# A change to a kernel

A Trainium2 kernel in raw Bass. Each change is traced through the code before it is run; then its result is given, and at the end why.

## The inputs

From the reference program:

~~~python
D_MODEL = 1024
BATCH = 1
SEQ = 512
DEPTH = 2
MEM_LEN = 256
HEAD_DIM = 64
DIFF_HEADS = 4
DIFF_QK = 32
DIFF_V = 2 * DIFF_QK
MLA_HEADS = 4
MLA_Q_RANK = 256
MLA_KV_RANK = 128
MLA_NOPE = 64
MLA_ROPE = 32
MLA_V = 64
SWA_Q_HEADS = 8
SWA_KV_HEADS = 2
SWA_GROUP = SWA_Q_HEADS // SWA_KV_HEADS
SWA_WINDOW = 128
D_MIX = DIFF_HEADS * DIFF_V + MLA_HEADS * MLA_V + SWA_Q_HEADS * HEAD_DIM
IN_SIZES = [DIFF_HEADS * 2 * DIFF_QK, DIFF_HEADS * 2 * DIFF_QK, DIFF_HEADS * DIFF_V,
            MLA_Q_RANK, MLA_KV_RANK, MLA_ROPE,
            SWA_Q_HEADS * HEAD_DIM, SWA_KV_HEADS * HEAD_DIM, SWA_KV_HEADS * HEAD_DIM]
D_IN = sum(IN_SIZES)
IN_SPLITS = [int(v) for v in np.cumsum(IN_SIZES)[:-1]]
X_HEADS = 4
X_HEAD_DIM = D_MODEL // X_HEADS
D_FF = -(-8 * D_MODEL // (3 * 256)) * 256
N_ALIBI = DIFF_HEADS + SWA_Q_HEADS
QBLK = 128
ROPE_THETA = 10000.0
EPS = 1e-6
N_MEM = 256
MIX_HALF = D_MODEL // 2
A_HEADS = 4
A_HEAD_DIM = MIX_HALF // A_HEADS
PAD_MULTIPLE = 2048
def setup_inputs(seed=0):
    out = dict(first_inputs(seed))
    for name, value in second_inputs(seed + 1).items():
        if name != "x":
            out[name + "_2"] = value
    return out
def setup_inputs(seed=0):
    import zlib
    import numpy as np
    out = dict(_drawn_inputs(seed))
    spreads = {}
    factors = {'diff_head_g': 2.928,
     'mla_q_norm_g': 8.0,
     'mla_kv_norm_g': 8.0,
     'g_x_pre': 3.226,
     'g_x_post': 2.923,
     'g_ffn_pre': 2.871,
     'g_ffn_post': 3.966,
     'mem_norm_g_2': 8.0,
     'mix_norm_g_2': 4.55,
     'xattn_norm_g_2': 8.0,
     'mlp_norm_g_2': 4.621,
     'ev_q_norm_g_2': 8.0,
     'ev_k_norm_g_2': 8.0,
     'ev_conv_b_2': 3.495,
     'ev_gate_a_b_2': 8.0,
     'ev_gate_x_b_2': 8.0,
     'od_scale_2': 4.84,
     'xa_q_norm_g_2': 8.0,
     'xa_k_norm_g_2': 8.0}
    for name, (base, spread) in spreads.items():
        noise = np.random.default_rng([zlib.crc32(name.encode()), seed]).standard_normal(out[name].shape)
        drawn = base * np.exp(spread * noise) if base else spread * noise
        out[name] = __import__('jax').numpy.asarray(drawn.astype(out[name].dtype))
    for name, factor in factors.items():
        out[name] = (out[name] * factor).astype(out[name].dtype)
    return out
~~~

## The kernel

This version passes the check below. Parts that the changes do not touch are left out, as marked.

~~~python
# ... lines 1 to 4 stand in the diff
F32 = mybir.dt.float32
F32R = mybir.dt.float32r
I32 = mybir.dt.int32
ACT = mybir.ActivationFunctionType
ALU = mybir.AluOpType
AX_X = mybir.AxisListType.X
P = 128
S = 512
TB = S // P
D = 1024
KD = D // P
DEPTH = 2
MEM = 256
MB = MEM // P
EPS = 1e-6
LOWEST = -3.0e38
MASKED = 1.0e30
DIFF_HEADS, DIFF_QK, DIFF_V = 4, 32, 64
MLA_HEADS, MLA_NOPE, MLA_ROPE, MLA_V = 4, 64, 32, 64
MLA_QK = MLA_NOPE + MLA_ROPE
MLA_Q_RANK, MLA_KV_RANK = 256, 128
SWA_HEADS, SWA_KV, SWA_D, SWA_W = 8, 2, 64, 128
N_ALIBI = DIFF_HEADS + SWA_HEADS
X_HEADS, X_D = 4, 256
# ... lines 29 to 37 left out
TILE = 1024
# ... lines 39 to 55 left out
class Product:
    def __init__(self, key, weights, layer, k, outs, src, data, leave, width=S, k0=0, src0=0, group=4, blocks=0, per=2,
# ... lines 58 to 62 left out
        self.half, self.after, self.made = more.get("half", 0), more.get("after"), more.get("made")
        self.tiles = []
        if blocks:
            self.n_out = blocks
            n = sum(w for _, w in outs)
            for c, kn in pieces(k, per):
                self.tiles.append(dict(c=c, kn=kn, cols=tuple(outs), m0=0, g=blocks, n=n, last=c + kn == k, group=0))
        else:
            self.n_out = len(outs)
            for gi, (m0, g) in enumerate(pieces(len(outs), group)):
                cols = tuple(c for o in outs[m0:m0 + g] for c in o)
                rows = TILE // (P * g)
                first = k % rows
                for c, kn in ([(0, first)] if first else []) + [(first + a, b) for a, b in pieces(k - first, rows)]:
                    self.tiles.append(dict(c=c, kn=kn, cols=cols, m0=m0, g=g, n=P * g, last=c + kn == k, group=gi))
        for tile in self.tiles:
            tile["product"] = self
    def bank_freed(self, m):
        if self.leave in ("add_x", "window"):
            return "x_new", (self.x_new, m + (self.half if self.leave == "window" else 0))
# ... lines 83 to 97 left out
class HeadNorm:
    def __init__(self, key, product, dst, heads, width, gain, scale, made):
        self.key, self.product, self.dst, self.heads, self.width = key, product, dst, heads, width
        self.gain, self.scale, self.made = gain, scale, made
        self.chunks = [c for h in heads for c in h]
class Schedule:
    def __init__(self):
        self.steps, self.tiles, self.bank, self.before = [], [], {}, {}
# ... lines 106 to 110 left out
        self.norm_of, self.mem_chunks, self.background, self.phases = {}, {}, [], 0
        self.mem_turn = []
    def step(self, *what):
        self.steps.append(what)
# ... lines 115 to 117 left out
    def take(self, what, freed, group=None):
        if group is None:
            group = range(6) if self.background else range(8)
# ... lines 121 to 128 left out
    def product(self, p, banks=None, cut=None, norm=None):
        for n, tile in enumerate(p.tiles):
            tile["i"] = len(self.tiles)
            self.tiles.append(tile)
# ... lines 133 to 136 left out
            for part in parts:
# ... lines 138 to 140 left out
                if tile["last"]:
                    if norm and part[0] == 0:
                        self.rows(norm)
# ... lines 144 to 146 left out
                yield n, part
    def run_product(self, p, norm=None, beside=None, banks=None, cut=None, after=None):
        n = 0
        if norm:
            first = p.tiles[3]
            cut = {3: [(0, 1), (1, first["g"] - 1)]}
        for n, part in self.product(p, banks, cut, norm):
            if norm and n == 2:
                self.roots(norm)
            if norm and n == 3 and part[0] == 0:
                continue
            if after:
                after(n, part)
            if beside:
                next(beside, None)
    def run(self, r, chunks, width, tok, rows, adders, gain=None, x=None):
        self.runs[r] = dict(width=width, tok=tok, rows=rows, gain=gain, x=x, chunks=chunks, previous=self.last_run,
                            adders=adders)
        self.last_run = r
        for c in range(1, chunks):
            b = self.square_turn % 2
            self.square_turn += 1
            self.square_slot[(r, c)] = (b, self.square_freed[b])
            self.square_freed[b] = self.added(r, c)
    def added(self, r, c):
        return ("added_p" if self.runs[r]["adders"][c] == "pool" else "added_v", (r, c))
    def pre_norm(self, r, gain, x):
        self.run(r, KD, S, "rstd_tok", "rstd", ["pool"] * 6 + ["dve"] * 2, gain, x)
        self.norm_of[x] = r
    def roots(self, r, group=None):
        self.take(("roots", r), ("rooted", ("roots", r)), group)
        self.root_before[r], self.last_root = self.last_root, r
        self.diagonal(r)
        self.step("roots", r)
# ... lines 181 to 185 left out
    def rows(self, r, group=None):
        self.take(("spread", r), ("rooted", ("rows", r)), group)
        self.step("rows", r)
    def post_norm(self, r, n, gain, x, x_new, after):
        self.roots(r)
# ... lines 191 to 201 left out
    def fill(self, n):
        while n > 0 and self.background:
            if next(self.background[0], "end") == "end":
                self.background.pop(0)
            else:
                n -= 1
    def fill_all(self):
        while self.background:
# ... lines 210 to 233 left out
        after = self.last_tile()
# ... lines 235 to 237 left out
    def mem_part(self, key, which, gain, c, dest):
        g = len(self.mem_turn)
        self.mem_turn.append((key, c))
        self.mem_chunks[(key, c)] = g
        self.step("mem_part", key, which, gain, c, dest)
    def mem_parts(self, key, which, gain, dest):
        self.step("mem_begin", key, which)
        yield
        for c in range(KD):
            self.mem_part(key, which, gain, c, dest)
            if c % 2:
                yield
    def mem_keys(self, key, which, l, data, banks):
        w = ("w_xkv", "xa_w_kv_2")[which]
        p = Product((key, "keys"), w, l, KD, chunk_columns(0, KD), key, data, "mem_k", MEM, group=2, made=which)
        for _ in self.product(p, banks):
            yield
        if which == 1:
            self.head_freed = [None] * 4
            for h in range(0, X_HEADS, 2):
                heads = [[2 * i, 2 * i + 1] for i in (h, h + 1)]
                yield from self.head_norm(HeadNorm((key, "norm", h), (key, "keys"), "kT", heads, MEM, ("xa_k_norm_g_2", 2 * l), 1.0,
                                                   "v_mem"), banks)
    def mem_values(self, key, which, l, half, data, banks):
        w = ("w_xkv", "xa_w_kv_2")[which]
        p = Product((key, "values", half), w, l, KD, ((D + MIX * half, MIX),), key, data, "mem_v", blocks=MB, made=which,
                    half=half)
        for _ in self.product(p, banks):
            yield
    def mem_job(self, key, which, l, gain, dest, halves, banks=(6, 7)):
        yield from self.mem_parts(key, which, gain, dest)
        yield from self.mem_keys(key, which, l, dest, banks)
        for half in range(halves):
            yield from self.mem_values(key, which, l, half, dest, banks)
    def head_norm(self, hn, banks=None):
        for c in hn.chunks:
# ... lines 274 to 276 left out
            self.head_freed[slot] = ("summed", ("roots", hn.key))
        self.step("head_square", hn)
        yield
        self.take(("roots", hn.key), ("rooted", ("roots", hn.key)), banks)
# ... lines 281 to 283 left out
        yield
# ... lines 285 to 289 left out
    def with_head_norms(self, p, norm, norms):
        followers, due = [], []
        def after(n, part):
# ... lines 293 to 296 left out
            if part[-1] in norms and p.tiles[n]["last"]:
                f = self.head_norm(norms[part[-1]])
                next(f)
                followers.append(f)
# ... lines 301 to 306 left out
def position_tables(s):
    s.step("pos_load")
    yield
    s.step("pos_split")
    yield
    s.step("pos_dist")
    yield
    s.step("pos_near")
    yield
    s.step("pos_angles")
def latents(s, l):
    s.step("lat_norm", l)
    yield
    for c in range(3):
        s.take(("lat", l, c), ("src_lo", (("lat", l), c)), (6, 7))
        s.step("lat_turn", l, c)
        yield
    waiting = []
    def heads(n):
        if n >= 0:
            s.take(("heads", l, n), ("turn_copy", ("heads", l, n)), (6, 7))
            s.step("heads", l, n)
    cut = {0: [(t, 1) for t in range(TB)]}
    q = Product(("q_up", l), "mla_w_q_up", l, 2, ((0, 384),), ("lat", l), "in", "q_up", blocks=TB)
    for n, part in s.product(q, (6, 7), cut):
        heads(part[0] - 1)
        yield
    kv = Product(("kv_up", l), "mla_w_kv_up", l, 1, ((0, 512),), ("lat", l), "in", "kv_up", src0=2, blocks=TB, per=1)
    for n, part in s.product(kv, (6, 7), cut):
# ... lines 336 to 361 stand in the diff
    for _ in beside:
        pass
    s.phase()
    s.step("lam", l)
    swa = Product(("swa", l), "w_in", l, KD, SWA_FEATURES, norm, "in", "mix_qk", group=2, norm=norm, half=len(DIFF_FEATURES))
    s.background.append(s.product(swa, (6, 7)))
    units = [dict(t=t, h=h, col=8 * t + 2 * h, turn=t, first=h == 0, finish=h == 3, width=S)
             for t in range(TB) for h in range(DIFF_HEADS)]
    s.attend(Attend(("diff_a", l), "diff", units, 2, ("left_v", (vals.key, TB - 1)), l), 5)
    s.fill_all()
    s.phase()
    lat = Product(("lat", l), "w_in", l, KD, MIX_LATENT, norm, "in", "lat", blocks=TB, norm=norm)
    s.run_product(lat)
    s.background.append(latents(s, l))
    units = [dict(t=t, h=h, col=8 * t + h, turn=t, first=h == 0, finish=h == 7, width=BANDS[t][1] * P)
             for t in range(TB) for j in range(SWA_HEADS // 2) for h in (j, j + 4)]
    s.attend(Attend(("swa_a", l), "swa", units, 2, ("left_v", (swa.key, len(SWA_FEATURES) - 1)), l, pair=2), 14)
# ... lines 379 to 387 stand in the diff
    mla = Attend(("mla_a", l), "mla", units, 2, ("turn_copy", ("heads", l, 2 * TB - 1)), l)
    s.attend(mla, steps)
    s.fill_all()
    turn = ("mix_o", l)
    s.turn_tokens(turn, range(KD), ("left_v", (mla.key, "finish", len(units) - 1)))
    s.phase()
    post, key = ("post", 1, l, "mix"), ("mem", 0, l, 1)
    s.run(post, KD, S, "rstd_tok", "rstd", ["dve"] * KD)
    out = Product(("w_out", l), "w_out", l, KD, chunk_columns(0, KD), turn, "in", "wide", gain=("g_mix_post", KD * l), post=post)
    s.run_product(out, None, s.mem_parts(key, 0, ("g_x_mem", KD * l), "mem"))
    s.background.append(s.mem_values(key, 0, l, 1, "mem", (6, 7)))
    s.fill(2)
    new, n = ("x", 1, l, "mix"), ("pre", 1, l, "x")
    s.post_norm(post, n, ("g_x_pre", KD * l), x, new, s.last_tile())
    return n, new
def add_to_x(s, p, n):
    for tile, part in s.product(p, cut={7: [(m, 1) for m in range(4)]}):
        i = s.last_tile()
        for c in {4: (0, 1), 5: (2, 3)}.get(tile, ()):
            s.step("chunk", n, c, i)
        if tile == 7:
            for c in {4: (4,), 5: (5,), 7: (6, 7)}.get(part[0], ()):
                s.step("chunk", n, c, i - 1 if c < 6 else i)
def cross(s, which, l, norm, x, next_gain, post_gain=None):
    w_q, w_o = (("w_xq", "w_xo"), ("xa_w_q_2", "xa_w_o_2"))[which]
    s.phase()
    q = Product(("xq", which, l), w_q, l, KD, chunk_columns(0, KD), norm, "in", "xq", norm=norm, made=which)
    ready = ("left_v", (q.key, KD - 1))
    if which == 0:
        s.run_product(q, norm)
    else:
# ... lines 419 to 421 left out
        after, followers = s.with_head_norms(q, norm, norms)
        s.run_product(q, norm, after=after)
        s.drain(followers)
        ready = ("left_v", (norms[7].key, KD - 1))
    units = [dict(t=t, h=h, col=X_HEADS * t + h, turn=X_HEADS * t + h, first=True, finish=True, width=MEM)
             for t in range(TB) for h in range(X_HEADS)]
    a = Attend(("cross_a", which, l), "cross", units, 2, ready, l, which)
    s.attend(a)
    turn = ("cross_o", which, l)
    s.turn_tokens(turn, range(KD), ("left_v", (a.key, "finish", len(units) - 1)))
    new, n = ("x", 1 + which, l, "cross"), ("pre", 1 + which, l, "ffn")
    if which == 0:
        post = ("post", 1, l, "cross")
        s.run(post, KD, S, "rstd_tok", "rstd", ["dve"] * KD)
        out = Product(("xo", which, l), w_o, l, KD, chunk_columns(0, KD), turn, "in", "wide", gain=(post_gain, KD * l), post=post)
        s.run_product(out)
        s.post_norm(post, n, (next_gain, KD * l), x, new, s.last_tile())
    else:
        s.pre_norm(n, (next_gain, KD * l), new)
        add_to_x(s, Product(("xo", which, l), w_o, l, KD, chunk_columns(0, KD), turn, "in", "add_x", x_old=x, x_new=new), n)
    return n, new
def ffn(s, l, norm, x, next_n, next_gain):
    s.phase()
    post = ("post", 1, l, "ffn")
    for half, (a0, n) in enumerate(FF_HALVES):
        made = ("h", 1, l, half)
        p = Product(("ffn_in", l, half), "w_ffn_in", l, KD, ffn_columns(a0, n), norm, "in", "gate_up", norm=norm, made=made,
                    after=s.last_tile() if half else None)
        s.run_product(p, None if half else norm)
        if half:
# ... lines 452 to 458 stand in the diff
def relu_mlp(s, l, norm, x, next_n):
    s.phase()
    for half, (a0, n) in enumerate(FF2_HALVES):
        made = ("h", 2, l, half)
        p = Product(("mlp_in", l, half), "mlp_w1_2", l, KD, chunk_columns(P * a0, n), norm, "in", "relu", made=made,
                    after=s.last_tile() if half else None)
        s.run_product(p, None if half else norm)
        if half == 0:
            s.step("square_rows", norm)
        new = ("x", 2, l, "mlp", half)
        after = s.last_tile()
        p = Product(("mlp_out", l, half), "mlp_w2_2", l, n, chunk_columns(0, KD), made, "h", "mlp_out", k0=a0, norm=norm,
                    x_old=x, x_new=new)
        x = new
        if half and next_n:
            s.pre_norm(next_n, None, new)
            last = {t: [(m, 1) for m in range(4)] for t, tile in enumerate(p.tiles) if tile["last"]}
            for tile, part in s.product(p, cut=last):
                if p.tiles[tile]["last"]:
                    s.step("chunk", next_n, part[0], after)
        else:
            s.run_product(p)
    return next_n, x
def pool_mixer(s, l, norm, x):
    s.phase()
    key = ("mem", 1, l)
    memory = iter(s.mem_job(key, 1, l, ("mem_norm_g_2", 0), "mem", 0, None))
    s.roots(norm)
    next(memory, None)
    next(memory, None)
    s.rows(norm)
# ... lines 490 to 492 left out
    def window(g):
        p = Product(("window", g), "od_pool_w_2", 0, 2, chunk_columns(0, 2), src, "in", "window", k0=2 * g, src0=2 * g,
                    gain=("od_scale_2", 2 * g), x_old=x, x_new=new, half=2 * g)
# ... lines 496 to 507 left out
    after = s.last_tile()
    sums(0)
    for c in range(KD):
# ... lines 511 to 524 left out
        if c == 5:
            memory = s.mem_values(key, 1, l, 0, "mem", None)
    for _ in s.mem_values(key, 1, l, 1, "mem", None):
        pass
    return n, new
def recurrence(s):
    for c in range(4):
        if c:
            s.step("lru_finish", c - 1)
        for part in range(3):
            s.step("lru", c, part)
            yield
    s.step("lru_finish", 3)
def attention_and_lru(s, l, norm, x):
# ... lines 539 to 542 left out
    s.run_product(rg, norm)
    s.step("gate_src")
    for which, name in enumerate(("ev_gate_a_w_2", "ev_gate_x_w_2")):
# ... lines 546 to 548 left out
        s.tiles.append(tile)
# ... lines 550 to 556 left out
    norms = {m: HeadNorm((qk.key, m), qk.key, "qk2", [[i] for i in range(m - 3, m + 1)], S,
                         ("ev_q_norm_g_2" if m == 3 else "ev_k_norm_g_2", 0), P ** -0.5 if m == 3 else 1.0, "v_mem")
             for m in (3, 7)}
    after, followers = s.with_head_norms(qk, None, norms)
    s.run_product(qk, None, lru, after=after)
    s.drain(followers)
    v = Product(("v2", l), "ev_w_in_2", 0, KD, ((2 * MIX, MIX),), norm, "in", "v2", blocks=TB, norm=norm)
    s.run_product(v, None, lru)
# ... lines 565 to 567 left out
    s.background.append(s.mem_job(("mem", 1, l), 1, l, ("mem_norm_g_2", 0), "halves", 2))
    units = []
    for h2 in range(8):
        for t in ((3, 0), (2, 1))[h2 // 4]:
            h = h2 % 4
            units.append(dict(t=t, h=h, col=4 * t + h, turn=t, first=h == 0, finish=h == 3, width=(t + 1) * P))
# ... lines 574 to 608 left out
class Signals:
    NAMES = ("mm scores turned weighted summed "
             "w_hi src_hi left_a exp turn_copy squared rooted small_a "
# ... lines 612 to 615 left out
    def __init__(self, nc, ctx):
        self.named = {n: Signal(n, ctx.enter_context(nc.semaphore(n))) for n in self.NAMES}
# ... lines 618 to 620 left out
        self.squared, self.rooted, self.small_a = (at[n] for n in self.NAMES[10:13])
# ... lines 622 to 634 left out
    def wait_ge(self, signal, key):
        if self.counting:
            return
        value = signal.at[key]
        if self.passed.get(signal.name, 0) < value:
            self.passed[signal.name] = value
            self.engine.wait_ge(signal.sem, value)
# ... lines 642 to 660 left out
    def wait_before(self, *names):
        for name in names:
            signal = self.notes.get((name, self.now))
            if signal is not None:
                self.wait_ge(signal, ("before", self.now, name))
# ... lines 666 to 670 left out
def in_rows(t, n):
    return t[:, :, :].rearrange("p a b -> p (a b)").rearrange("p (t f) -> p t f", t=n)
def halves_of(t):
    return t[:, 0:4, :].rearrange("p a (b c) -> p (a b) c", b=2)
class Tensors:
    def __init__(self, nc, ctx, dram, outT):
# ... lines 677 to 679 left out
        def sb(space, name, shape, dt=F32):
            count[0] += 1
            return space.enter_context(nc.sbuf_tensor(f"{name}_{count[0]}", shape, dt))
        self.bank = [ctx.enter_context(nc.psum_tensor(f"bank{i}", [P, 512], F32)) for i in range(8)]
        self.xT = sb(ctx, "xT", [P, KD, S])
        self.in_hi = sb(ctx, "in_hi", [P, KD, S], F32R)
        self.in_lo = sb(ctx, "in_lo", [P, KD, S], F32R)
        self.wide = sb(ctx, "wide", [P, KD, S])
        self.stage = sb(ctx, "stage", [P, STAGES, TILE])
        self.w_hi = sb(ctx, "w_hi", [P, SPLITS, TILE], F32R)
        self.w_lo = sb(ctx, "w_lo", [P, SPLITS, TILE], F32R)
        self.squares = sb(ctx, "squares", [P, 2, S])
        self.sq_sum = sb(ctx, "sq_sum", [P, S])
        self.diagonal = sb(ctx, "diagonal", [P, 2, TB, P])
        self.head_roots = sb(ctx, "head_roots", [P, 4 * TB])
        self.mem_stage = sb(ctx, "mem_stage", [P, 2, MEM])
        self.kT = sb(ctx, "kT", [P, KD, MEM])
        self.v_mem = sb(ctx, "v_mem", [P, MB, D])
        self.rstd = sb(ctx, "rstd", [P, S])
        self.log_decay = sb(ctx, "log_decay", [P, 4, 4])
        self.sqrt_table = sb(ctx, "sqrt_table", [P, 1])
        self.rstd_tok = sb(ctx, "rstd_tok", [P, TB])
        self.root_tok = sb(ctx, "root_tok", [P, 4 * TB])
        self.mem_rstd = [sb(ctx, f"mem_rstd{i}", [P, MEM]) for i in range(2)]
        self.mem_rstd_tok = [sb(ctx, f"mem_rstd_tok{i}", [P, MB]) for i in range(2)]
        self.ident = sb(ctx, "ident", [P, P])
        self.ones = sb(ctx, "ones", [P, P])
        self.eps = sb(ctx, "eps", [P, 1])
        self.gains = sb(ctx, "gains", [P, dram["gains"].shape[1]])
        self.constants = sb(ctx, "constants", [P, dram["constants"].shape[1]])
        self.o_tok = in_rows(self.wide, TB)
        self.lat = self.v_mem[:, :, :].rearrange("p a b -> p (a b)")[:, 0:TB * LATENT].rearrange("p (t f) -> p t f", t=TB)
# ... lines 712 to 718 stand in the diff
            self.turned[kind] = sb(space, "turned", [P, 2, width])
        with ExitStack() as block1:
            self.dist = sb(block1, "dist", [P, TB, S])
            self.near = sb(block1, "near", [P, TB, 3 * P])
            self.cosines = sb(block1, "cosines", [P, TB, ROPE_HALF])
            self.sines = sb(block1, "sines", [P, TB, ROPE_HALF])
            self.rows = sb(block1, "rows", [P, dram["rows"].shape[1]])
            with ExitStack() as mix:
                self.qk = sb(mix, "qk", [P, 9, S])
                self.vals = sb(mix, "vals", [P, TB, 384])
                with ExitStack() as tables:
                    self.pos_row = sb(tables, "pos_row", [P, S], I32)
                    self.pos_hi = sb(tables, "pos_hi", [P, S], I32)
                    self.pos_lo = sb(tables, "pos_lo", [P, S], I32)
                    self.pos_tok = sb(tables, "pos_tok", [P, TB], I32)
                    self.tok_hi = sb(tables, "tok_hi", [P, TB], I32)
                    self.tok_lo = sb(tables, "tok_lo", [P, TB], I32)
                    self.posf = sb(tables, "posf", [P, TB])
                    self.tok_hif = sb(tables, "tok_hif", [P, TB])
                    self.tok_lof = sb(tables, "tok_lof", [P, TB])
                    self.t0 = sb(tables, "t0", [P, S])
                    self.t1 = sb(tables, "t1", [P, S])
                    self.ang = sb(tables, "ang", [P, TB, ROPE_HALF])
# ... lines 742 to 762 left out
                self.mem_hi1 = sb(mix, "mem_hi", [P, KD, MEM], F32R)
                self.mem_lo1 = sb(mix, "mem_lo", [P, KD, MEM], F32R)
        with ExitStack() as first:
            first.enter_context(nc.sbuf_tensor("block1_kept", [P, TB * S + TB * 3 * P + 2 * TB * ROPE_HALF
                                                               + dram["rows"].shape[1]], F32))
            with ExitStack() as space:
# ... lines 769 to 772 left out
                attention(space, "cross", 3, MEM)
# ... lines 774 to 783 left out
        with ExitStack() as space:
            self.mem_hi2 = sb(space, "mem_hi", [P, KD, MEM], F32R)
            self.mem_lo2 = sb(space, "mem_lo", [P, KD, MEM], F32R)
# ... lines 787 to 806 left out
    def row(self, name, a=0, n=None):
        at, width = self.r_at[name]
        return self.rows[:, at + a:at + a + (width if n is None else n)]
# ... lines 810 to 812 left out
    def source(self, data, l=0):
# ... lines 814 to 819 left out
        if data == "mem":
            return (self.mem_hi1[:, :, :], self.mem_lo1[:, :, :]) if l == 0 else (self.mem_hi2[:, :, :], self.mem_lo2[:, :, :])
        return (self.h_hi1[:, :, :], self.h_lo1[:, :, :]) if l == 1 else (self.h_hi2[:, :, :], self.h_lo2[:, :, :])
    def squares_of_heads(self, made):
        return in_rows(self.v_mem, 4) if made == "v_mem" else self.head_sq[:, :, :]
    def to_norm(self, dst):
        return {"kT": self.kT, "qT": self.qT, "qk2": self.qk2}[dst]
    def factors(self, run):
        if run["tok"] == "rstd_tok":
            return self.rstd_tok[:, :], self.rstd[:, :]
        i = run["tok"][1]
        return self.mem_rstd_tok[i][:, :], self.mem_rstd[i][:, :]
def run_steps(schedule, handlers):
    for kind, *what in schedule.steps:
        if kind in handlers:
            handlers[kind](*what)
def tensor_program(pe, schedule, sig, t):
# ... lines 837 to 843 left out
    def source_of(p):
        return t.source(p.data, p.made if p.data == "mem" else p.src[1])
    def product(tile, part):
# ... lines 847 to 850 left out
        for m in part:
            what, q = ("out", p.key, m), m - tile["m0"]
            bank = bank_free(what) if c0 == 0 else t.bank[schedule.bank[what]]
            for j in range(tile["kn"]):
# ... lines 855 to 857 left out
                if p.blocks:
                    out, rows = bank[:, 0:tile["n"]], slice(m * P, (m + 1) * P)
                    pe.wait_ge(sig.src_lo, (p.src, p.src0 + c))
                    pe.engine.matmul(out, src_hi[:, p.src0 + c, rows], hi[:, j, :], start=first, stop=False)
                    pe.engine.matmul(out, src_hi[:, p.src0 + c, rows], lo[:, j, :], start=False, stop=False)
                    mm = pe.engine.matmul(out, src_lo[:, p.src0 + c, rows], hi[:, j, :], start=False, stop=last)
# ... lines 864 to 883 left out
    def sum_features(bank, key, sources, width):
# ... lines 885 to 888 left out
        mm.then_inc(pe.up(sig.summed, ("roots", key)), 1)
    def roots(r):
        run = schedule.runs[r]
        bank = bank_free(("roots", r))
        pe.wait_ge(sig.made_p, "constants")
        pe.wait_ge(*sig.event(schedule.added(r, run["chunks"] - 1)))
        sum_features(bank, r, [t.sq_sum[:, 0:run["width"]]], run["width"])
# ... lines 896 to 903 left out
    def head_roots(hn):
        bank = bank_free(("roots", hn.key))
        sq = t.squares_of_heads(hn.made)
# ... lines 907 to 945 left out
    def values_of(a, u):
# ... lines 947 to 954 left out
        if a.kind == "cross":
            return 0, [t.v_mem[:, b, X_D * h:X_D * (h + 1)] for b in range(MB)]
# ... lines 957 to 986 left out
    run_steps(schedule, dict(product=product, gate=gate, roots=roots, rows=spread_run, spread=spread_run, turn=turn,
                             head_roots=head_roots, head_spread=head_spread, lat_turn=lat_turn, heads=heads, attend=attend,
                             phase=pe.phase))
def scalar_program(act, schedule, sig, t):
    tiles, dram = schedule.tiles, t.dram
    everyone = ("tensor", "scalar", "vector", "gpsimd")
    def setup():
        for name, place in (("gains", t.gains), ("constants", t.constants), ("ident", t.ident)):
            act.engine.dma_start(place[:, :], dram[name][:, :]).then_inc(act.up(sig.small_in, "small", by=16), 16)
        act.engine.dma_start(t.rows[:, :], dram["rows"][:, :]).then_inc(act.up(sig.rows_in, "rows", by=16), 16)
# ... lines 997 to 1009 left out
    def square(r, c, src):
        run = schedule.runs[r]
        act.wait_before("vector", "scalar")
        if c == 0:
            if run["previous"]:
                act.wait_ge(sig.summed, ("roots", run["previous"]))
            out = t.sq_sum[:, 0:run["width"]]
        else:
# ... lines 1018 to 1020 left out
            out = t.squares[:, slot, 0:run["width"]]
# ... lines 1022 to 1027 left out
    def chunk(n, c, after):
        run = schedule.runs[n]
        x_ready(run["x"], c)
        if run["gain"]:
            if after is not None:
                act.wait_ge(sig.mm, ("tile", after))
            act.engine.activation(t.in_hi[:, c, :], t.xT[:, c, :], ACT.Copy,
                                  scale=t.gain(run["gain"], c)).then_inc(act.up(sig.src_hi, (n, c)), 1)
        square(n, c, t.xT[:, c, :])
    def leave(p, m):
# ... lines 1038 to 1058 left out
        elif p.leave == "gate_up":
# ... lines 1060 to 1069 left out
            act.engine.activation(h_hi[:, i, :], t.up[:, b, :], ACT.Copy).then_inc(act.up(sig.src_hi, (p.made, i)), 1)
        elif p.leave == "relu":
# ... lines 1072 to 1078 left out
            act.engine.activation(h_hi[:, m, :], t.relu[:, m % 2, :], ACT.Copy).then_inc(act.up(sig.src_hi, (p.made, m)), 1)
# ... lines 1080 to 1110 left out
    def root(key, n, count):
        before = schedule.root_before[key]
        act.wait_ge(sig.summed, ("roots", key))
# ... lines 1114 to 1116 left out
        bank = t.bank[schedule.bank[("roots", key)]]
        act.engine.activation(t.root_tok[:, 0:n], bank[:, 0:n], ACT.Sqrt, scale=1.0 / count,
                              bias=t.eps[:, 0:1]).then_inc(act.up(sig.rooted, ("roots", key)), 1)
    def roots(r):
        root(r, schedule.runs[r]["width"] // P, D)
    def rows(r):
        run = schedule.runs[r]
        act.wait_ge(sig.summed, ("spread", r))
        act.engine.activation(t.factors(run)[1], t.bank[schedule.bank[("spread", r)]][:, 0:run["width"]],
                              ACT.Copy).then_inc(act.up(sig.rooted, ("rows", r)), 1)
    def head_square(hn):
        sq = t.squares_of_heads(hn.made)
# ... lines 1129 to 1153 left out
    def mem_square(r, i, c):
        act.wait_ge(sig.whole_in[i], i)
        square(r, c, t.mem_now[:, c, :])
# ... lines 1157 to 1256 left out
    run_steps(schedule, dict(setup=setup, split=split, chunk=chunk, product=product, leave=leave_part, gate=gate, gate_src=gate_src, roots=roots,
                             rows=rows, head_square=head_square, head_roots=head_roots, turn=turn, plain=plain,
                             mem_part=mem_part, mem_square=mem_square, lat_norm=lat_norm, lat_turn=lat_turn, heads=heads,
# ... lines 1260 to 1267 left out
def vector_program(dve, schedule, sig, t):
    tiles = schedule.tiles
    everyone = ("tensor", "scalar", "vector", "gpsimd")
# ... lines 1271 to 1280 left out
    def add_squares(r, c):
        run = schedule.runs[r]
        if c < 1 or run["adders"][c] != "dve":
            return
        total = t.sq_sum[:, 0:run["width"]]
# ... lines 1286 to 1288 left out
        dve.engine.tensor_tensor(total, total, t.squares[:, schedule.square_slot[(r, c)][0], 0:run["width"]],
                                 ALU.add).then_inc(dve.up(sig.added_v, (r, c)), 1)
    def mem_square(r, i, c):
# ... lines 1292 to 1300 left out
    def chunk(n, c, after):
        run = schedule.runs[n]
        if run["gain"]:
            dve.wait_ge(sig.src_hi, (n, c))
            dve.engine.scalar_tensor_tensor(t.in_lo[:, c, :], t.xT[:, c, :], t.gain(run["gain"], c), t.in_hi[:, c, :].bitcast(F32),
# ... lines 1306 to 1322 left out
    def roots(r):
        run = schedule.runs[r]
        blocks = run["width"] // P
        add_squares(r, run["chunks"] - 1)
        tok = t.factors(run)[0]
        dve.wait_ge(sig.rooted, ("roots", r))
        dve.settle()
        dve.engine.reciprocal(tok, t.root_tok[:, 0:blocks]).then_inc(dve.up(sig.small_v, ("recip", r)), 1)
        dve.settle()
        diagonal(r, tok, blocks, 1.0)
    def head_square(hn):
        sq = t.squares_of_heads(hn.made)
# ... lines 1335 to 1343 left out
    def head_roots(hn):
        n = len(hn.heads) * hn.width // P
        dve.wait_ge(sig.rooted, ("roots", hn.key))
# ... lines 1347 to 1358 left out
    def scaled(p, m, out, bank, by):
        dve.wait_ge(sig.rooted, ("rows", p.norm))
        dve.wait_before(*everyone)
        dve.engine.tensor_tensor(out, bank[:, :], by, ALU.mult).then_inc(dve.up(sig.left_v, (p.key, m)), 1)
    def leave(p, m):
# ... lines 1364 to 1370 left out
        if p.leave == "mix_qk":
            f = p.half + m
            scale = t.constant("diff_scale", f, 1) if f < 2 else t.constant("swa_scale", f - 4, 1) if 4 <= f < 8 else None
            if scale is None:
                scaled(p, m, t.qk[:, f, :], bank, t.rstd[:, :])
                return
            dve.wait_ge(sig.rooted, ("rows", p.norm))
            dve.wait_before(*everyone)
            dve.engine.scalar_tensor_tensor(t.qk[:, f, :], bank[:, :], scale, t.rstd[:, :], ALU.mult,
                                            ALU.mult).then_inc(dve.up(sig.left_v, (p.key, m)), 1)
        elif p.leave in ("vals", "lat", "v2"):
            out, n = {"vals": (t.vals, 384), "lat": (t.lat, LATENT), "v2": (t.v2, MIX)}[p.leave]
            dve.wait_ge(sig.small_v, ("recip", p.norm))
            dve.wait_before(*everyone)
            dve.engine.tensor_scalar(out[:, m, :], bank[:, 0:n], t.rstd_tok[:, m:m + 1], None,
                                     ALU.mult).then_inc(dve.up(sig.left_v, (p.key, m)), 1)
        elif p.leave == "xq" and p.made == 0:
            dve.wait_ge(sig.rooted, ("rows", p.norm))
            dve.wait_before(*everyone)
            dve.engine.scalar_tensor_tensor(t.qT[:, m, :], bank[:, :], X_D ** -0.5, t.rstd[:, :], ALU.mult,
                                            ALU.mult).then_inc(dve.up(sig.left_v, (p.key, m)), 1)
        elif p.leave == "xq":
            scaled(p, m, t.qT[:, m, :], bank, t.rstd[:, :])
        elif p.leave == "qk2":
            scaled(p, m, t.qk2[:, m, :], bank, t.rstd[:, :])
        elif p.leave == "rg":
            scaled(p, m, t.rg[:, m, :], bank, t.rstd[:, :])
# ... lines 1398 to 1409 stand in the diff
                                     None, ALU.mult).then_inc(dve.up(sig.left_v, (p.key, m)), 1)
        elif p.leave == "ffn_out":
            dve.wait_ge(sig.left_a, ("first", p.post, m))
            dve.engine.tensor_tensor(t.wide[:, m, :], t.wide[:, m, :], bank[:, :], ALU.add).then_inc(dve.up(sig.left_v, (p.key, m)), 1)
            add_squares(p.post, m - 1)
        elif p.leave == "gate_up":
            gate_up(p, m, bank)
        elif p.leave == "relu":
            relu(p, m, bank)
        elif p.leave == "mlp_out":
            dve.wait_ge(sig.small_v, ("squared_rows", p.norm))
            dve.wait_before(*everyone)
            if p.half:
                dve.wait_ge(sig.x_new, (p.x_old, m))
            dve.engine.tensor_tensor(t.wide[:, m, :], bank[:, :], t.rstd[:, :], ALU.mult).then_inc(dve.up(sig.left_v, (p.key, m)), 1)
            x_free(p.x_old, m)
            dve.wait_ge(sig.left_v, (p.key, m))
            dve.engine.tensor_tensor(t.xT[:, m, :], t.xT[:, m, :], t.wide[:, m, :], ALU.add).then_inc(dve.up(sig.x_new, (p.x_new, m)), 1)
        elif p.leave == "add_x":
            x_free(p.x_old, m)
            dve.engine.tensor_tensor(t.xT[:, m, :], t.xT[:, m, :], bank[:, :],
                                     ALU.add).then_inc(dve.up(sig.x_new, (p.x_new, m)), 1)
        elif p.leave == "window":
            c = p.half + m
# ... lines 1434 to 1441 left out
    def gate_up(p, m, bank):
        i, b = m // 2, (m // 2) % 2
        dve.wait_ge(sig.rooted, ("rows", p.norm))
# ... lines 1445 to 1452 left out
        if i >= 2:
            dve.wait_ge(sig.src_lo, (p.made, i - 2))
# ... lines 1455 to 1461 left out
        dve.wait_ge(sig.src_hi, (p.made, i))
        dve.engine.tensor_tensor(h_lo[:, i, :], t.up[:, b, :], h_hi[:, i, :].bitcast(F32),
                                 ALU.subtract).then_inc(dve.up(sig.src_lo, (p.made, i)), 1)
    def relu(p, m, bank):
# ... lines 1466 to 1469 left out
        else:
            dve.wait_ge(sig.src_lo, (p.made, m - 2))
        r = t.relu[:, m % 2, :]
        dve.engine.tensor_scalar(r, bank[:, :], 0.0, None, ALU.max).then_inc(dve.up(sig.left_v, (p.key, m)), 1)
        dve.wait_ge(sig.src_hi, (p.made, m))
        dve.engine.tensor_tensor(h_lo[:, m, :], r, h_hi[:, m, :].bitcast(F32), ALU.subtract).then_inc(dve.up(sig.src_lo, (p.made, m)), 1)
    def square_rows(norm):
        dve.wait_ge(sig.rooted, ("rows", norm))
# ... lines 1478 to 1480 left out
    def rotate(out, x, b, heads, freed, made):
# ... lines 1482 to 1495 left out
        dve.engine.tensor_tensor(out[:, :, ROPE_HALF:MLA_ROPE], ra, rb, ALU.add).then_inc(dve.up(sig.small_v, made), 1)
# ... lines 1497 to 1570 left out
    def lam(l):
        lam_init = 0.8 - 0.6 * float(np.exp(-0.3 * l))
        lp = t.row("diff_lambda", 4 * DIFF_QK * l, 4 * DIFF_QK).rearrange("p (a b d) -> p a b d", a=2, b=2)
        dve.wait_ge(sig.rows_in, "rows")
# ... lines 1575 to 1783 left out
    def pool_h(l, norm, x, c):
        dve.wait_ge(sig.rooted, ("rows", norm))
# ... lines 1786 to 1816 left out
    run_steps(schedule, dict(setup=setup, split=split, chunk=chunk, apply=apply, roots=roots, product=product, leave=leave_part, gate=gate,
                             gate_src=gate_src, head_square=head_square, head_roots=head_roots, head_spread=head_spread,
                             turn=turn, plain=plain, mem_part=mem_part, mem_square=mem_square, lat_norm=lat_norm, lat_turn=lat_turn, lam=lam,
# ... lines 1820 to 1822 left out
def gpsimd_program(pool, schedule, sig, t):
    everyone = ("tensor", "scalar", "vector", "gpsimd")
# ... lines 1825 to 1827 left out
    def add_squares(r, c):
        run = schedule.runs[r]
        if c < 1 or run["adders"][c] != "pool":
            return
        total = t.sq_sum[:, 0:run["width"]]
# ... lines 1833 to 1835 left out
        pool.engine.tensor_tensor(total, total, t.squares[:, schedule.square_slot[(r, c)][0], 0:run["width"]],
# ... lines 1837 to 1863 left out
def sync_program(sp, schedule, sig, t):
    tiles, dram = schedule.tiles, t.dram
    everyone = ("tensor", "scalar", "vector", "gpsimd")
    def load(i):
# ... lines 1868 to 1870 left out
        if i >= STAGES:
            sp.wait_ge(sig.w_lo, i - STAGES)
        sp.engine.dma_start(t.stage[:, s, 0:n], dram["weights"][i, :, 0:n]).then_inc(sp.up(sig.stage_in[s], i, by=16), 16)
    def setup():
        for i in range(4):
            part = slice(2 * i, 2 * i + 2)
            sp.engine.dma_start(t.xT[:, part, :], dram["xT"][:, part, :]).then_inc(sp.up(sig.x_in[i], "x", by=16), 16)
            if i < STAGES:
                load(i)
    def split(i):
        load(i + STAGES)
    def product(tile, part):
        if part[0] == tile["m0"]:
            load(tile["i"] + AHEAD + STAGES)
    def gate(tile, which):
        load(tile["i"] + AHEAD + STAGES)
    def pos_load():
        sp.engine.dma_start(t.pos_tok[:, :], dram["pos_tok"][:, :]).then_inc(sp.up(sig.pos_in, by=16), 16)
        sp.engine.dma_start(t.pos_row[:, :], dram["pos_row"].broadcast_to((P, S))).then_inc(sp.up(sig.pos_in, "pos", by=16), 16)
    def load_mem(key, which, c):
        g = schedule.mem_chunks[(key, c)]
        if g >= 2:
            sp.wait_ge(sig.src_lo, schedule.mem_turn[g - 2])
        sp.engine.dma_start(t.mem_stage[:, g % 2, :], dram["memT"][which, :, c, :]).then_inc(sp.up(sig.mem_in[g % 2], (key, c), by=16), 16)
    def mem_begin(key, which):
        load_mem(key, which, 0)
        load_mem(key, which, 1)
    def mem_part(key, which, gain, c, dest):
# ... lines 1899 to 1905 stand in the diff
    def finish(x):
        for part in (slice(0, 4), slice(4, KD)):
            for c in range(part.start, part.stop):
                sp.wait_ge(sig.x_new, (x, c))
            sp.engine.dma_start(t.outT[:, part, :], t.xT[:, part, :]).then_inc(sp.up(sig.stored, "out", by=16), 16)
        sp.wait_ge(sig.stored, "out")
    run_steps(schedule, dict(setup=setup, split=split, product=product, gate=gate, pos_load=pos_load, mem_begin=mem_begin,
                             mem_part=mem_part, mem_whole=mem_whole, finish=finish, phase=sp.phase))
def two_blocks(nc, schedule, dram, outT):
    with ExitStack() as ctx:
        sig, t, notes = Signals(nc, ctx), Tensors(nc, ctx, dram, outT), {}
        for counting in (True, False):
            for signal in sig.named.values():
                signal.count = 0
            engines = [Quiet()] * 5 if counting else [nc.tensor, nc.scalar, nc.vector, nc.gpsimd, nc.sync]
            tensor, scalar, vector, gpsimd, sync = (Lane(name, engine, counting, notes) for name, engine in zip(
                ("tensor", "scalar", "vector", "gpsimd", "sync"), engines))
            tensor_program(tensor, schedule, sig, t)
            scalar_program(scalar, schedule, sig, t)
            vector_program(vector, schedule, sig, t)
            gpsimd_program(gpsimd, schedule, sig, t)
            sync_program(sync, schedule, sig, t)
GAINS = [("g_mix_pre", KD), ("g_mix_post", KD), ("g_x_pre", KD), ("g_x_mem", KD), ("g_x_post", KD), ("g_ffn_pre", KD),
         ("g_ffn_post", KD), ("mla_q_norm_g", 2), ("mla_kv_norm_g", 1), ("mem_norm_g_2", KD), ("mix_norm_g_2", KD),
# ... lines 1930 to 1958 left out
def lay_out(inputs):
# ... lines 1960 to 1968 left out
    for name, _ in GAINS:
# ... lines 1970 to 1972 left out
        parts.append(part)
    gains = np.concatenate(parts, axis=1)
    at, row_at, parts = 0, {}, []
    for name in ROWS:
# ... lines 1977 to 1979 left out
        parts.append(part)
    rows = np.tile(np.concatenate(parts, axis=1), (P, 1))
    cols, log_count = shape_constants()
    at, constant_at = 0, {}
    for name, a in cols:
        constant_at[name] = (at, a.shape[1])
        at += a.shape[1]
    constants = np.concatenate([a for _, a in cols], axis=1)
    def features(a):
        return np.ascontiguousarray(a[0].T.reshape(KD, P, -1).transpose(1, 0, 2))
    arrays = {
        "weights": weights, "gains": gains, "rows": rows, "constants": constants, "log_count": log_count,
        "ident": np.eye(P, dtype=np.float32), "xT": features(f["x"]),
        "memT": np.stack([features(f["mem"]), features(f["mem_2"])]),
        "pos_row": f["positions"].reshape(1, S), "pos_tok": np.ascontiguousarray(f["positions"].reshape(TB, P).T),
    }
    return schedule, arrays, dict(gain_at=gain_at, row_at=row_at, constant_at=constant_at)
def declare(nc, arrays, places):
    dram = {n: nc.dram_tensor(f"{n}_dram", a.shape, mybir.dt.from_np(a.dtype), kind="ExternalInput").ap()
            for n, a in arrays.items()}
    dram.update(places)
    outT = nc.dram_tensor("outT_dram", (P, KD, S), F32, kind="ExternalOutput").ap()
    return dram, outT
def kernel(**inputs):
# ... lines 2004 to 2010 stand in the diff
    got = r.results[0]["outT_dram"]
    return np.ascontiguousarray(got.transpose(1, 0, 2).reshape(D, S).T)[None]
~~~

## The check

Each version is built for the chip and then run in the instruction-level simulator with its race detector on. The run must end, and the outputs must be finite and agree with the reference within bounds. A version can fail by a data race, a semaphore race, a deadlock, NaN or inf, wrong values, a read of memory that it has not written, or a refusal by the build. The simulator fills memory that was never written with NaN and refuses most reads of bytes that still belong to an earlier tile.

## Change 1, to the kernel above

~~~diff
--- before.py
+++ after.py
@@ -1,4 +1,5 @@
 from contextlib import ExitStack
+from itertools import chain
 import numpy as np
 import concourse.bass as bass
 from concourse import mybir
@@ -336,26 +337,23 @@
         heads(TB + part[0] - 1)
         yield
     heads(2 * TB - 1)
-def mem_factors(s):
-    for i in range(2):
-        s.step("mem_whole", i)
-        yield
-        r = ("mem", i)
-        s.run(r, KD, MEM, ("mem_tok", i), ("mem_rows", i), ["dve"] * KD)
-        yield
-        for c in range(KD):
-            s.step("mem_square", r, i, c)
-            if c % 2:
-                yield
-        yield
-        s.roots(r, (6, 7))
-        yield
-        s.rows(r, (6, 7))
-        yield
+def mem_factors(s, i):
+    r = ("mem", i)
+    s.run(r, KD, MEM, ("mem_tok", i), ("mem_rows", i), ["dve"] * KD)
+    for c in range(KD):
+        s.step("mem_square", r, i, c)
+        if c % 2:
+            yield
+    s.roots(r)
+    yield
+    s.rows(r)
+    yield
 def mix(s, l, norm, x):
     s.phase()
-    beside = position_tables(s) if l == 0 else iter(())
+    beside = chain(position_tables(s), mem_factors(s, 0)) if l == 0 else iter(())
     diff = Product(("diff", l), "w_in", l, KD, DIFF_FEATURES, norm, "in", "mix_qk", norm=norm)
+    if l == 0:
+        s.step("mem_whole", 0)
     s.run_product(diff, norm, beside)
     vals = Product(("vals", l), "w_in", l, KD, MIX_VALUES, norm, "in", "vals", blocks=TB, norm=norm)
     s.run_product(vals, None, beside)
@@ -379,9 +377,6 @@
     s.fill_all()
     s.phase()
     steps = 17
-    if l == 0:
-        s.background.append(mem_factors(s))
-        steps += 20
     s.background.append(s.mem_job(("mem", 0, l, 0), 0, l, ("g_x_mem", KD * l), "halves", 1))
     units = [dict(t=t, h=h, col=4 * t + h, turn=t, first=h == 0, finish=h == 3, width=S)
              for t in range(TB) for h in range(MLA_HEADS)]
@@ -452,7 +447,11 @@
             s.run(post, KD, S, "rstd_tok", "rstd", ["pool"] * (KD - 3) + ["dve"] * 3)
         p = Product(("ffn_out", l, half), "w_ffn_out", l, n, chunk_columns(0, KD), made, "h", "ffn_out" if half else "ffn_first",
                     k0=a0, gain=("g_ffn_post", KD * l), post=post)
-        s.run_product(p)
+        beside = iter(())
+        if l == 0 and half == 0:
+            s.step("mem_whole", 1)
+            beside = mem_factors(s, 1)
+        s.run_product(p, None, beside)
     new = ("x", 1, l, "ffn")
     s.post_norm(post, next_n, next_gain, x, new, s.last_tile())
     return next_n, new
@@ -712,7 +711,7 @@
         self.head_tok = self.kT[:, :, :].rearrange("p a b -> p (a b)")[:, 0:2 * 384].rearrange("p (s f) -> p s f", s=2)
         self.gate, self.up = in_rows(self.kT, 4)[:, 0:2, :], in_rows(self.v_mem, 4)[:, 0:2, :]
         self.relu = self.gate
-        self.mem_now = in_rows(self.v_mem, KD)
+        self.mem_now = sb(ctx, "mem_now", [P, KD, MEM])
         self.exps, self.turned = {}, {}
         def attention(space, kind, depth, width):
             self.exps[kind] = sb(space, "exps", [P, depth, width])
@@ -1398,12 +1397,12 @@
             if m < 4:
                 convolve(p, m)
         elif p.leave == "mem_k":
-            dve.wait_ge(sig.rooted, ("rows", ("mem", 1)))
+            dve.wait_ge(sig.rooted, ("rows", ("mem", p.made)))
             dve.wait_before(*everyone)
             dve.engine.tensor_tensor(t.kT[:, m, :], bank[:, 0:MEM], t.mem_rstd[p.made][:, :],
                                      ALU.mult).then_inc(dve.up(sig.left_v, (p.key, m)), 1)
         elif p.leave == "mem_v":
-            dve.wait_ge(sig.rooted, ("rows", ("mem", 1)))
+            dve.wait_ge(sig.rooted, ("rows", ("mem", p.made)))
             dve.wait_ge(sig.small_v, ("recip", ("mem", p.made)))
             dve.wait_before(*everyone)
             dve.engine.tensor_scalar(t.v_mem[:, m, MIX * p.half:MIX * (p.half + 1)], bank[:, :], t.mem_rstd_tok[p.made][:, m:m + 1],
@@ -1899,7 +1898,6 @@
         if c + 2 < KD:
             load_mem(key, which, c + 2)
     def mem_whole(i):
-        sp.wait_before(*everyone)
         if i:
             sp.wait_ge(sig.squared, (("mem", i - 1), KD - 1))
         sp.engine.dma_start(t.mem_now[:, :, :], dram["memT"][i, :, :, :]).then_inc(sp.up(sig.whole_in[i], i, by=16), 16)
@@ -2004,7 +2002,7 @@
     import concourse.bacc as bacc
     from concourse.bass_utils import run_bass_kernel_spmd
     schedule, arrays, places = lay_out(inputs)
-    nc = bacc.Bacc("TRN2", target_bir_lowering=False, num_devices=1, dynamic_dma_scratch_size=8192)
+    nc = bacc.Bacc("TRN2", target_bir_lowering=False, num_devices=1, dynamic_dma_scratch_size=4096)
     dram, outT = declare(nc, arrays, places)
     two_blocks(nc, schedule, dram, outT)
     r = run_bass_kernel_spmd(nc, [{f"{n}_dram": a for n, a in arrays.items()}], core_ids=[0])
~~~

### Trace

1. The diff, hunk by hunk.
   - `chain` is imported.
   - `mem_factors(s, i)` handles one memory. It no longer emits `mem_whole`, has fewer yields, and calls `s.roots(r)` and `s.rows(r)` without the group (6, 7).
   - `mix` chains `mem_factors(s, 0)` after `position_tables` at l == 0, and emits `mem_whole` 0 before the diff product.
   - The MLA background loses `mem_factors` and its 20 extra steps.
   - `ffn` at l == 0, half 0 emits `mem_whole` 1 and runs `mem_factors(s, 1)` beside `ffn_out`.
   - `mem_now` changes from an alias of `v_mem` to its own [128, 8, 256] F32 tensor.
   - The `mem_k` and `mem_v` waits name `("mem", p.made)`.
   - `sp.wait_before(*everyone)` leaves `mem_whole`.
   - The DMA scratch goes from 8192 to 4096.

2. Is all of `mem_factors(s, 0)` emitted? `diff` has 4 outputs (its `half` partner starts at feature 4), so rows = 1024/512 = 2 and k = 8 gives 4 tiles. Tile 3 is cut in two, and its first part hits `continue`. That makes 4 calls of `next(beside)`: pos_load, pos_split, pos_dist, pos_near. `vals` with per=2 has 4 tiles, at least 4 calls. The first gives pos_angles, then `s.run` and squares 0 and 1, because chain enters the second generator when the first ends. The next three give squares 2/3, 4/5 and 6/7. `for _ in beside: pass` emits roots and rows. Everything lies before `s.phase()`.

3. Is all of `mem_factors(s, 1)` emitted? D_FF = 2816 is 22 chunks. If a half has 11, rows = 2 gives first = 1 plus five pairs, so 6 tiles per group and 12 in all. Six `next` calls suffice: four pairs of squares, roots, rows. The exact `FF_HALVES` line is left out, but any split near the middle leaves far more than six. Emission is complete.

4. Do runs interleave on `sq_sum` and `squares`? `s.run(("mem", 0), ...)` executes at the first vals tile. The pre norm's roots are emitted in `diff` at n == 2, so `previous` is already summed in step order. ACT waits `sig.summed, ("roots", run["previous"])` before it writes `sq_sum` for c = 0. The slots for c = 1 to 7 alternate, and `square_freed` carries the pre norm's last adds into the new run. The next run is post mix, whose `previous` is now `("mem", 0)`, already emitted.
   For memory 1 the previous run is the ffn pre norm, whose roots are emitted in `ffn_in` half 0. `s.run(post, ...)` stands under `if half:`, so it comes after memory 1 ends. `ffn_first` has no printed square bookkeeping in DVE, and post's slots are registered only in half 1. The runs do not overlap.

5. Who fills `mem_now`, and can the second load overwrite early? ACT waits `sig.whole_in[i], i` and then reads `t.mem_now[:, c, :]`. The transfer adds the full 16 to its own semaphore per i, and the Trainium skill's DMA page says only the full 16 means all data has landed. For i = 1 SP waits `sig.squared, (("mem", 0), KD - 1)`. ACT is a strict FIFO, so square 7 completes after squares 0 to 6. The printed reader is ACT; the DVE `mem_square` body is left out, and its printed helper `add_squares` reads only `squares` and `sq_sum`.

6. Does removing `sp.wait_before(*everyone)` expose anything? It guarded the bytes of `v_mem` when they were shared. The new tensor sits in `ctx` for the whole kernel and has no alias in the printed lines. The first load has no earlier user and the second is covered by step 5. The scope of the removed wait has nothing left to protect.

7. Do moved roots collide with accumulating banks? For memory 0, roots and rows come after all vals tiles. For memory 1, roots is emitted at the fifth `next`, after tile 4 of group 0, with four output banks open and eight in the group since no background runs. The choice inside `take` is left out. If it rotates, roots is the fifth take and rows the sixth, outside the four held; group 1 then takes two more banks and wraps onto group 0's, which have left. The existing `run_product` with a norm places roots among four open banks in the same way, and `bank_free` waits on the recorded event. No overlap is shown.

8. Can roots deadlock? PE waits `added` of chunk 7, which DVE issues in `roots` through `add_squares(r, run["chunks"] - 1)` before it waits `rooted`. ACT `root` waits `summed` and the earlier root. DVE reaches the step after leaves of earlier steps only. The chain is add, sum, root, reciprocal, diagonal, spread, rows, all in step order. SP's wait before `mem_whole` 1 concerns squares finished in the first mix, so weight loads behind it are not held. No cycle.

9. Does `root_tok` stay safe? `roots` sets `root_before[r]` and `last_root`, and `root` reads that entry before its waits; the two wait lines themselves are left out. The same bookkeeping follows the new order. `lat_norm` is left out; it now follows memory 0's roots across a phase, where before it followed the pre norm's roots. `rstd`, which the ffn still needs for half 1, is not touched, since `factors` sends memory i to `mem_rstd[i]` and `mem_rstd_tok[i]`.

10. Are the narrower waits enough? For made = 0 the read is `t.mem_rstd[0]`, written by ACT at rows `("mem", 0)`; `mem_rstd_tok[0]` has its own `recip` wait. For made = 1 the key is still `("mem", 1)`. Formerly the wait on memory 1 also guarded `v_mem` while `mem_now` lay in it. That alias is gone, and the other `v_mem` user before MLA, `lat`, belongs to the earlier phase, which `dve.wait_before(*everyone)` covers. The l = 1 pass already ran this job with no `mem_factors` beside it and with steps = 17, then `fill_all`.

11. `up` aliases `v_mem` and `gate` aliases `kT` during the ffn. Would memory 1's squares destroy them? The squares only read `mem_now`; with the old alias the load of memory 1 into it could overwrite `up`, though not `gate`; with a separate `mem_now` it shares no bytes with either. `squares`, `sq_sum` and `diagonal` are not ffn gate buffers.

12. Space. `mem_now` adds 8·256·4 = 8192 bytes per partition; the scratch gives back 4096, so the net growth is 4096. Printed `ctx` tensors include 65536 for `xT`, `in_hi`, `in_lo` and `wide`, but `STAGES`, `SPLITS`, `gains` and the MLA tensors are left out, so the total cannot be formed. The scratch is the SWDGE descriptor ring, and every printed `dma_start` is on ACT or SP, which are HWDGE, so a smaller ring starves none of them. This is the open risk.

13. New operands: ACT reads SBUF `mem_now` at FP32, DMA writes SBUF from `memT[i]` of matching shape [128, 8, 256]. Both are legal.

14. Weighing: no certain fault was met. The riskiest new access is the second load of `mem_now`, closed by `sp.wait_ge(sig.squared, (("mem", i - 1), KD - 1))`. What remains is a build refusal for space, then hidden bank choice or `root_tok` waits in `lat_norm`. The forecast is that the version passes.

Verdict before the run: it passes the check (chance of passing: 81 in 100).

### Result

The version passed the check.

## Why change 1 passed

A near version deadlocked:

~~~text
DeadlockException: Deadlock detected!
simulate(): machine quiescent with 54 timeline(s) still parked — deadlock:
  core 0 I-1253: parked on SemWait { wait: SyncWait { sync_type: semaphore, id: 115, ant_name: Some("left_v"), wait_mode: sem_ge_imm, wait_value: Some(39), wait_reg: None }, receive_overhead_ns: 29 }
  core 0 I-1271: parked on DeviceAc
~~~

From that version to this one:

~~~diff
--- before.py
+++ after.py
@@ -1398,10 +1398,10 @@
                 convolve(p, m)
         elif p.leave == "mem_k":
-            dve.wait_ge(sig.rooted, ("rows", ("mem", 1)))
+            dve.wait_ge(sig.rooted, ("rows", ("mem", p.made)))
             dve.wait_before(*everyone)
             dve.engine.tensor_tensor(t.kT[:, m, :], bank[:, 0:MEM], t.mem_rstd[p.made][:, :],
                                      ALU.mult).then_inc(dve.up(sig.left_v, (p.key, m)), 1)
         elif p.leave == "mem_v":
-            dve.wait_ge(sig.rooted, ("rows", ("mem", 1)))
+            dve.wait_ge(sig.rooted, ("rows", ("mem", p.made)))
             dve.wait_ge(sig.small_v, ("recip", ("mem", p.made)))
             dve.wait_before(*everyone)
~~~

The place most easily broken is the wait in `vector_program` before memory 0's keys and values. The change emits `("rows", ("mem", 0))` in the first `mix`, but `("rows", ("mem", 1))` only in `ffn`, beside `ffn_out` of half 0 at `l == 0`. The `mem_job` for memory 0 is background of the MLA attention, earlier than that. The passing version waits `sig.rooted, ("rows", ("mem", p.made))`. With `made` 0 this names a step already emitted, and `t.mem_rstd[p.made]` is what it writes.

The near version kept `("rows", ("mem", 1))`. DVE then stops at memory 0's `mem_k` until ACT has run a `rows` step that stands after the whole of cross attention in its own program. ACT must first pass steps that depend on the keys DVE has not written. The message shows a wait for `left_v` at 39 that is never met. `mem_k` raises `left_v` by `dve.up(sig.left_v, (p.key, m))`, so an increment missing behind that stall is the likely subject; neither the parked engine nor the pair is named. The rule comes from the code: each program runs its steps in schedule order, so a wait may not name a step that itself needs the waiter's later work. In the kernel before the change the same wait was harmless, since `mem_factors` ran for both memories ahead of `mem_job`.

On a chip. No chip run of this version is shown, and a pass in the simulator leaves that open.

The trace in hindsight. The forecast was right. Step 10 decided it, but only halfway: it asked whether the narrower waits are enough and found the right producers, and did not show that the old wait would now close a cycle. Step 8 looked for a deadlock in the roots chain and did not follow this one. The emission counts of steps 2 and 3 hold on recount: 4 calls in `diff`, 4 in `vals`, then 12 tiles against 6 calls if a half is 11 chunks. Steps 7, 9 and 12 rested on left-out lines of `take`, `root` and the allocation. The pass settles, for the simulator, that the space fits and that no race was reported in bank use or `root_tok`.

To carry over. When a change moves the step that signals an event later in the schedule, check every wait that names the event, and confirm each waiter's own later work is not needed before that step is reached.
